# A change to a kernel

A Trainium2 kernel in Tile for eight cores. Each change is traced through the code before it is run; then its result is given, and at the end why.

## The inputs

From the reference program:

~~~python
D_MODEL = 1024
BATCH = 1
SEQ = 1024
DEPTH = 1
CHUNK = 64
D_MIX = D_MODEL
SB_HEADS = 8
SB_HEAD_DIM = 64
D_SB = SB_HEADS * SB_HEAD_DIM
CONV_GROUPS = 8
D_CONV = D_MIX - D_SB
CONV_WIDTH = 3
Q_BLOCK = 128
D_IN_PROJ = 3 * D_SB + 3 * D_CONV
PEER_HEADS = 8
N_KEYS = 128
N_EXPERTS = N_KEYS * N_KEYS
D_KEY = 256
D_HALF = D_KEY // 2
TOPK_HALF = 16
TOPK = 16
TOKEN_BLOCK = 128
EPS = 1e-6
kernel_name = "hymba_stickbreak_shortconv_peer_block"
_drawn_inputs = setup_float32
def setup_float32(seed: int = 0) -> dict:
    key = jax.random.key(0)
    ks = jax.random.split(key, 16)
    f32 = jnp.float32
    def gain(k, n):
        return (1.0 + 0.02 * jax.random.normal(k, (DEPTH, n))).astype(f32)
    return {
        "x": jax.random.normal(ks[0], (BATCH, SEQ, D_MODEL), f32),
        "norm1_g": gain(ks[1], D_MODEL),
        "w_in": jax.random.normal(ks[2], (DEPTH, D_MODEL, D_IN_PROJ), f32) * D_MODEL ** -0.5,
        "q_norm_g": gain(ks[3], SB_HEAD_DIM),
        "k_norm_g": gain(ks[4], SB_HEAD_DIM),
        "conv_w": jax.random.normal(ks[5], (DEPTH, CONV_WIDTH, D_CONV), f32) * CONV_WIDTH ** -0.5,
        "sb_out_g": gain(ks[6], D_SB),
        "conv_out_g": gain(ks[7], D_CONV),
        "w_out": jax.random.normal(ks[8], (DEPTH, D_MIX, D_MODEL), f32) * D_MIX ** -0.5,
        "norm2_g": gain(ks[9], D_MODEL),
        "peer_w_q": jax.random.normal(ks[10], (DEPTH, D_MODEL, PEER_HEADS * D_KEY), f32) * D_MODEL ** -0.5,
        "peer_sub_keys": jax.random.normal(ks[11], (DEPTH, 2, N_KEYS, D_HALF), f32) * D_HALF ** -0.5,
        "peer_u": jax.random.normal(ks[12], (DEPTH, N_EXPERTS, D_MODEL), f32) * D_MODEL ** -0.5,
        "peer_v": jax.random.normal(ks[13], (DEPTH, N_EXPERTS, D_MODEL), f32) * 0.5,
    }
def setup_float32(seed=0):
    import zlib
    import numpy as np
    out = dict(_drawn_inputs(seed))
    spreads = {}
    factors = {'q_norm_g': 11.161,
     'k_norm_g': 15.521,
     'conv_out_g': 2.81,
     'sb_out_g': 5.178,
     'norm2_g': 3.55}
    for name, (base, spread) in spreads.items():
        noise = np.random.default_rng([zlib.crc32(name.encode()), seed]).standard_normal(out[name].shape)
        drawn = base * np.exp(spread * noise) if base else spread * noise
        out[name] = __import__('jax').numpy.asarray(drawn.astype(out[name].dtype))
    for name, factor in factors.items():
        out[name] = (out[name] * factor).astype(out[name].dtype)
    return out
def setup_inputs():
    return {k: jnp.asarray(v).astype(jnp.bfloat16) for k, v in setup_float32(0).items()}
~~~

## The kernel

This version passes the check below.

~~~python
from concourse import mybir, bass
AF = mybir.ActivationFunctionType
OP = mybir.AluOpType
AX = mybir.AxisListType
BF = mybir.dt.bfloat16
F16 = mybir.dt.float16
F32 = mybir.dt.float32
I32 = mybir.dt.int32
GROUPS = [list(range(8))]
EPS = 1e-6
KB = 1024
NH = 2
TH = 512
TO = 64
BIG = 1.0e30
def input_shard_spec():
    cores = ("core_a", "core_b", "hbm")
    return {"peer_u": (None, cores, None), "peer_v": (None, cores, None)}
def kernel(tc, ins, outs):
    nc = tc.nc
    pid = nc.sync.partition_id()
    pida = nc.scalar.partition_id()
    x = ins["x"][0]
    out = outs[0][0]
    E = mybir.EngineType
    big_cm = tc.sbuf_pool(name="big", bufs=1)
    nrm_cm = tc.sbuf_pool(name="nrm", bufs=1)
    ps_cm = tc.psum_pool(name="ps", bufs=8)
    with big_cm as big, nrm_cm as nrm, ps_cm as psp:
        def bt(shape, dt, off, name):
            return big.tile(shape, dt, name=name, offset=off)
        turn = {}
        def rt(shape, dt, offs, name):
            turn[name] = turn.get(name, -1) + 1
            return bt(shape, dt, offs[turn[name] % len(offs)], name)
        def ps(shape=(128, 512), dt=F32, name="b", tag="b"):
            return psp.tile(list(shape), dt, name=name, tag=tag, bufs=3 if tag == "u" else 5)
        def bcast(dst, src, **kw):
            with tc.collective(replica_groups=GROUPS, shared_outs=[dst], sems=1) as cc:
                (r,) = cc.sems
                inc = cc.remote_dma_broadcast_einops(dst, src, remote_sem=r, **kw)
                cc.wait_inc(r, inc, acquire=[dst])
        g1t = nrm.tile([8, 128], BF, name="g1t")
        nc.scalar.dma_start(out=g1t[:], in_=ins["norm1_g"][0].rearrange("(a p) -> a p", p=128))
        xT = bt([128, 8, 1024], BF, 112 * KB, "xT")
        wraw = bt([128, 6, 8, 64], BF, 144 * KB, "wraw")
        wi = ins["w_in"][0].rearrange("(a p) (g c) -> p a g c", p=128, g=6)
        def load_x(n, d):
            nc.sync.dma_start_transpose(out=xT[:, d:d + 2, n * 512:(n + 1) * 512], in_=x[n * 512:(n + 1) * 512, d * 128:(d + 2) * 128])
        for i in range(6):
            nc.scalar.dma_start(out=wraw[:, i], in_=wi[:, :, i, bass.ds(pida * 64, 64)])
            if i < 4:
                load_x(0, 2 * i)
        pidp = nc.gpsimd.partition_id()
        gt = nrm.tile([31, 128], BF, name="gt")
        nc.vector.memset(gt[:], 0.0)
        nc.gpsimd.dma_start(out=gt[16:17, 0:64], in_=ins["q_norm_g"][:, :])
        nc.gpsimd.dma_start(out=gt[17:18, 0:64], in_=ins["k_norm_g"][:, :])
        nc.gpsimd.dma_start(out=gt[28:31, 0:64], in_=ins["conv_w"][0][:, bass.ds(pidp * 64, 64)])
        nc.gpsimd.dma_start(out=gt[0:8, :], in_=ins["norm2_g"][0].rearrange("(a p) -> a p", p=128))
        nc.gpsimd.dma_start(out=gt[8:16, 0:64], in_=ins["sb_out_g"][0].rearrange("(a p) -> a p", p=64))
        nc.gpsimd.dma_start(out=gt[8:16, 64:128], in_=ins["conv_out_g"][0].rearrange("(a p) -> a p", p=64))
        for d in range(0, 8, 2):
            load_x(1, d)
        UT = [bt([128, 8, 1024], BF, 16 * KB * e, f"UT{e}") for e in range(2)]
        def load_u(e, d):
            nc.sync.dma_start_transpose(out=UT[e][:, d:d + 2, :],
                                        in_=ins["peer_u"][0][e * 1024:(e + 1) * 1024, d * 128:(d + 2) * 128])
        wout = bt([128, 8, 1024], BF, 32 * KB, "wout")
        for d in range(0, 8, 2):
            load_u(0, d)
        kT = nrm.tile([128, 2, 128], BF, name="keysT")
        for j in range(2):
            nc.sync.dma_start_transpose(out=kT[:, j, :], in_=ins["peer_sub_keys"][0, j])
        for r in range(0, 8, 4):
            for half in range(2):
                nc.sync.dma_start(out=wout[half * 64:half * 64 + 64, r:r + 4],
                                  in_=ins["w_out"][0][half * 512 + r * 64:half * 512 + (r + 4) * 64, :].rearrange("(r p) d -> p r d", p=64))
        xoT = []
        for h in range(NH):
            t = bt([128, 8, TO], BF, (144 + h) * KB, f"xoT{h}")
            nc.sync.dma_start(out=t[:], in_=xT[:, :, bass.ds(pid * TO + h * TH, TO)])
            xoT.append(t)
        wq = nrm.tile([128, 8, 256], BF, name="wq")
        ones = nrm.tile([128, 128], BF, name="ones")
        nc.vector.memset(ones[:], 1.0)
        blk = nrm.tile([128, 128], BF, name="blk")
        nc.vector.memset(blk[:], 0.0)
        nc.vector.memset(blk[0:64, 0:64], 1.0)
        nc.vector.memset(blk[64:128, 64:128], 1.0)
        idb = nrm.tile([128, 128], BF, name="idb")
        nc.gpsimd.affine_select(out=idb[:], in_=ones[:], pattern=[[1, 128]], base=0,
                                channel_multiplier=-1, compare_op=OP.is_equal, fill=0.0)
        tri = nrm.tile([128, 128], BF, name="tri")
        nc.gpsimd.affine_select(out=tri[:], in_=ones[:], pattern=[[-1, 128]], base=0,
                                channel_multiplier=1, compare_op=OP.is_gt, fill=0.0)
        hid = nrm.tile([128, 128], BF, name="hid")
        nc.gpsimd.tensor_tensor(hid[:], tri[:], idb[:], op=OP.add)
        nc.gpsimd.tensor_scalar(hid[:], hid[:], -BIG, None, op0=OP.mult)
        idf = nrm.tile([128, 128], F32, name="idf")
        nc.gpsimd.tensor_copy(idf[:], idb[:])
        iot = nrm.tile([128, 128], I32, name="iot")
        nc.gpsimd.iota(iot[:], pattern=[[1, 128]], base=0, channel_multiplier=0)
        iotc = nrm.tile([128, 50], I32, name="iotc")
        segs = []
        off = 0
        for a in range(8):
            nb = 16 // (a + 1)
            segs.append((a, off, nb))
            nc.gpsimd.iota(iotc[:, off:off + nb], pattern=[[1, nb]], base=a * 16, channel_multiplier=0)
            off += nb
        nc.gpsimd.iota(iotc[:, off:off + 8], pattern=[[16, 8]], base=8 * 16, channel_multiplier=0)
        tail_off = off
        iotm = nrm.tile([128, 128, 16], BF, name="iotm")
        nc.gpsimd.tensor_copy(iotm[:], iot[:].unsqueeze(2).to_broadcast([128, 128, 16]))
        sel = nrm.tile([128, 4, 128], BF, name="sel")
        nc.gpsimd.memset(sel[:], 0.0)
        def fill_sel():
            nc.vector.tensor_reduce(out=sel[:, 0, 0:16], in_=idb[:].rearrange("p (r i) -> p i r", i=16), axis=AX.X, op=OP.max)
            for m in range(1, 4):
                nc.vector.tensor_copy(sel[:, m, 32 * m:32 * m + 16], sel[:, 0, 0:16])
        epsc = nrm.tile([128, 1], F32, name="epsc")
        nc.vector.memset(epsc[:], EPS)
        pre = nrm.tile([128, 1], F32, name="pre")
        nc.scalar.activation(pre[:], epsc[:], AF.Sqrt)
        warm = ps(name="warm", tag="u")
        N2 = [slice(0, 512), slice(512, 1024)]
        pj = [[ps(name=f"pj{g}{n}", tag="b" if n == 0 else "u") for n in range(2)] for g in range(3)]
        pcs = ps([128, 2, 4, 4], F32, name="pc")
        pc = [pcs[:, 0], pcs[:, 1]]
        wg = [bt([128, 8, 128], F16, (64 + 2 * g) * KB, f"wg{g}") for g in range(3)]
        sq = [bt([128, 1024], BF, (80 + 2 * d) * KB, f"sq{d}") for d in range(8)]
        g1c = nrm.tile([128, 8], F32, name="g1c")
        gc = nrm.tile([128, 31], F32, name="gc")
        gqk = nrm.tile([128, 1], F32, name="gqk")
        def project_one(n, d, g):
            nc.tensor.matmul(pj[g][n][:], wg[g][:, d, :], xT[:, d, N2[n]], start=(d == 0), stop=(d == 7))
        def project(n, d):
            for g in range(3):
                project_one(n, d, g)
        def column_squares(n):
            step = 2 - n
            for j in range(4):
                for d in range(step - 1, 8, step):
                    c = n * 512 + j * 128
                    nc.tensor.matmul(pc[n][:, j, 0:1], sq[d][:, c:c + 128], ones[:, 0:1], start=(d == step - 1), stop=(d == 7))
        def square_x(n, d):
            nc.vector.tensor_tensor(sq[d][:, N2[n]], xT[:, d, N2[n]], xT[:, d, N2[n]], op=OP.mult)
        def load_phase():
            for _ in range(6):
                nc.tensor.matmul(warm[:], ones[:], ones[:, 0:1].to_broadcast([128, 512]), start=True, stop=True)
            g1p = ps([128, 8], BF, "g1p", "b")
            nc.tensor.transpose(g1p[:], g1t[:], idb[0:8, 0:8])
            nc.vector.tensor_copy(g1c[:], g1p[:])
            for i in range(6):
                nc.vector.tensor_tensor(wg[i // 2][:, :, (i % 2) * 64:(i % 2) * 64 + 64], wraw[:, i],
                                        g1c[:].unsqueeze(2).to_broadcast([128, 8, 64]), op=OP.mult)
                if 1 <= i <= 4:
                    for d in (2 * i - 2, 2 * i - 1):
                        square_x(0, d)
                    nc.vector.tensor_tensor(sq[d][:, 0:512], sq[d][:, 0:512], sq[d - 1][:, 0:512], op=OP.add)
            for d in range(8):
                project_one(0, d, 0)
            column_squares(0)
        def gains():
            gp = ps([128, 31], BF, "gp")
            nc.tensor.transpose(gp[:], gt[:], idb[0:31, 0:31])
            nc.vector.tensor_copy(gc[:], gp[:])
            nc.vector.scalar_tensor_tensor(gqk[0:64], gc[0:64, 16:17], 8.0, gc[0:64, 17:18], op0=OP.mult, op1=OP.mult)
            nc.gpsimd.tensor_copy(gob[:], gc[:, 8:16].unsqueeze(2).to_broadcast([128, 8, TO]))
        def rsqrt(dst, xin, tmp):
            nc.vector.tensor_scalar(dst.bitcast(I32), xin.bitcast(I32), -0.5, float(0x5f3759df), op0=OP.mult, op1=OP.add)
            for _ in range(2):
                nc.vector.scalar_tensor_tensor(tmp, dst, -0.5, xin, op0=OP.mult, op1=OP.mult)
                nc.vector.tensor_tensor(tmp, tmp, dst, op=OP.mult)
                nc.vector.scalar_tensor_tensor(dst, tmp, 1.5, dst, op0=OP.add, op1=OP.mult)
        H = slice(64, 128)
        L = slice(0, 64)
        f = []
        for n in range(2):
            o4 = 48 * KB + 8 * KB * n
            f.append(dict(
                sqk=bt([128, 512], BF, (182 + n) * KB, f"sqk{n}"),
                rr=nrm.tile([128, 3, 4], F32, name=f"rr{n}"),
                rk=nrm.tile([128, 4], F32, name=f"rk{n}"),
                wide=bt([128, 4, 2, 64], F32, o4, f"wide{n}"),
                qf=bt([64, 512], F32, o4 + 2 * KB, f"qf{n}"),
                iv=bt([64, 512], F32, o4 + 4 * KB, f"iv{n}"),
                iv2=bt([64, 512], F32, o4 + 6 * KB, f"ivq{n}"),
                q=bt([64, 512], F16, (176 + n) * KB, f"qT{n}"),
                k=bt([64, 512], F16, (178 + n) * KB, f"kN{n}"),
                vx=bt([128, 512], BF, (180 + n) * KB, f"vx{n}"),
                bc=bt([128, 512], BF, (150 + n) * KB, f"bc{n}"),
                v=bt([128, 4, 64], BF, 72 * KB + 512 * n, f"vs{n}"),
                u0=bt([128, 512], F32, 160 * KB + 8 * KB * n, f"u0{n}"),
                u=bt([128, 514], F32, 162 * KB + 8 * KB * n, f"uu{n}"),
                y=bt([128, 512], F32, 164 * KB + 8 * KB * n + 512, f"y{n}"),
                mixed=bt([128, TH], BF, (73 + n) * KB, f"mixed{n}")))
        mixed = [f[n]["mixed"] for n in range(2)]
        def squares(n):
            t = f[n]
            nc.scalar.activation(t["sqk"][:], pj[0][n][:], AF.Square)
            for j in range(4):
                nc.tensor.matmul(pc[n][:, j, 1:3], t["sqk"][:, j * 128:(j + 1) * 128], blk[:, 0:128:64], start=True, stop=True)
        def evac_k(n):
            nc.vector.tensor_copy(f[n]["k"][:], pj[0][n][H])
        def evac_vbc(n):
            nc.scalar.copy(f[n]["vx"][:], pj[1][n][:])
            nc.scalar.copy(f[n]["bc"][:], pj[2][n][:])
            nc.gpsimd.tensor_tensor(f[n]["u0"][L], f[n]["vx"][H], f[n]["bc"][H], op=OP.mult)
        def evac_q(n):
            nc.scalar.activation(f[n]["qf"][:], pj[0][n][L], AF.Identity, scale=gqk[L])
        def norms(n):
            t = f[n]
            rr = t["rr"]
            rx = rr if n == 0 else nrm.tile([128, 3, 4], F32, name="rx")
            nc.vector.tensor_scalar(rx[:, 0], pc[n][:, :, 0], 1.0 / 1024, EPS, op0=OP.mult, op1=OP.add)
            for i in (1, 2):
                nc.vector.scalar_tensor_tensor(rx[:, i], rx[:, 0], 64 * EPS, pc[n][:, :, i], op0=OP.mult, op1=OP.add)
            if n == 0:
                nc.scalar.activation(rr[:], rr[:], AF.Sqrt)
                nc.vector.reciprocal(rr[:], rr[:])
                nc.scalar.activation(pre[:], epsc[:], AF.Softplus)
            else:
                rs = nrm.tile([128, 3, 4], F32, name="rs")
                rsqrt(rr[:], rx[:], rs[:])
            nc.vector.tensor_copy(t["wide"][:], rr[:, 0:2].rearrange("p i j -> p j i").unsqueeze(3).to_broadcast([128, 4, 2, 64]))
            nc.vector.tensor_scalar(t["rk"][:], rr[:, 2], -1.0, None, op0=OP.mult)
        def scaled(n):
            t = f[n]
            wide = t["wide"]
            row = ps(name="row")
            for j in range(4):
                nc.tensor.matmul(row[:, j * 128:(j + 1) * 128], wide[:, j].rearrange("p i c -> p (i c)"), idf[:], start=True, stop=True)
            nc.vector.tensor_tensor(t["q"][:], t["qf"][:], row[H], op=OP.mult)
            nc.scalar.copy(t["iv"][:], row[L])
            nc.scalar.activation(t["iv2"][:], row[L], AF.Square)
        def evac_v(n):
            t = f[n]
            vp = ps([128, 4, 64], BF, "vp")
            for j in range(4):
                nc.tensor.transpose(vp[:, j, :], t["vx"][L, j * 128:(j + 1) * 128], idb[0:64, 0:64])
            nc.vector.tensor_tensor(t["v"][:], vp[:], t["rr"][:, 0].unsqueeze(2).to_broadcast([128, 4, 64]), op=OP.mult)
        def conv_a(n):
            t = f[n]
            u = t["u"]
            nc.gpsimd.tensor_tensor(u[L, 2:514], t["u0"][L], t["iv2"][:], op=OP.mult)
            if n == 0:
                nc.gpsimd.memset(u[L, 0:2], 0.0)
            else:
                nc.gpsimd.tensor_copy(u[L, 0:2], f[0]["u"][L, 512:514])
            nc.gpsimd.tensor_scalar(t["y"][L], u[L, 2:514], gc[L, 30:31], None, op0=OP.mult)
            nc.gpsimd.tensor_tensor(t["u0"][L], t["bc"][L], t["iv"][:], op=OP.mult)
        def conv_tap(n, w):
            t = f[n]
            u, y = t["u"], t["y"]
            nc.vector.scalar_tensor_tensor(y[L], u[L, w:512 + w], gc[L, 28 + w:29 + w], y[L], op0=OP.mult, op1=OP.add)
        def conv_out(n):
            t = f[n]
            nc.vector.tensor_tensor(t["mixed"][H, :], t["y"][L], t["u0"][L], op=OP.mult)
        l2 = [bt([128, 512], F32, (96 + 2 * j) * KB, f"l2{j}") for j in range(8)]
        at = [dict(S=None, z={}, cols={}, a={}, o=None) for _ in range(2)]
        def att_z(q, j):
            A = at[q]
            c0 = max(0, 128 * j - 512 * q)
            N = 512 - c0
            A["cols"][j] = (c0, N)
            diag = j >= 4 * q
            z = ps(name="z")
            nc.tensor.matmul(z[:, :N], f[j // 4]["k"][:, (j % 4) * 128:(j % 4) * 128 + 128], f[q]["q"][:, c0:512],
                             start=True, stop=not diag)
            if diag:
                nc.tensor.matmul(z[:, 0:128], idb[:], hid[:], start=False, stop=True)
            A["z"][j] = z
        def att_step(q, j):
            A = at[q]
            c0, N = A["cols"][j]
            z, S = A["z"][j], A["S"]
            sp = rt([128, 512], F16, [128 * KB, 129 * KB, 75 * KB, 76 * KB], "sp")
            nc.scalar.activation(sp[:, c0:512], z[:, :N], AF.Softplus, scale=f[j // 4]["rr"][:, 2, j % 4:j % 4 + 1])
            nc.scalar.activation(l2[j][:, :N], z[:, :N], AF.Softplus, scale=f[j // 4]["rk"][:, j % 4:j % 4 + 1])
            C = ps(name="C")
            nc.tensor.matmul(C[:, :N], tri[:], sp[:, c0:512], start=True, stop=(S is None))
            if S is not None:
                c0p = A["c0p"]
                nc.tensor.matmul(C[:, c0p - c0:N], ones[:], S[:, c0p:512], start=False, stop=True)
            if j > 0:
                S2 = rt([128, 512], BF, [131 * KB, 132 * KB, 133 * KB], "S")
                if S is None:
                    nc.vector.tensor_copy(S2[:, c0:512], sp[:, c0:512])
                else:
                    if c0p > c0:
                        nc.vector.tensor_copy(S2[:, c0:c0p], sp[:, c0:c0p])
                    nc.vector.tensor_tensor(S2[:, c0p:512], sp[:, c0p:512], S[:, c0p:512], op=OP.add)
                A["S"] = S2
                A["c0p"] = c0
            nc.vector.tensor_tensor(l2[j][:, :N], l2[j][:, :N], C[:, :N], op=OP.add)
        def att_exp(q, j):
            A = at[q]
            c0, N = A["cols"][j]
            a = rt([128, 512], BF, [134 * KB, 135 * KB, 130 * KB, 77 * KB], "a")
            nc.scalar.activation(a[:, c0:512], l2[j][:, :N], AF.Exp, scale=-1.0)
            A["a"][j] = a
        def att_o(q, j):
            A = at[q]
            c0, N = A["cols"][j]
            if A["o"] is None:
                A["o"] = ps(name="o")
            nc.tensor.matmul(A["o"][0:64, c0:512], f[j // 4]["v"][:, j % 4, :], A["a"][j][:, c0:512], start=(j == 0), stop=(j == 4 * q + 3))
        def attend(q):
            nc.vector.tensor_copy(mixed[q][0:64, :], at[q]["o"][0:64, :])
        gob = nrm.tile([128, 8, TO], BF, name="gob")
        h2T = [bt([128, 8, 8, TO], BF, (64 + 8 * h) * KB, f"h2T{h}") for h in range(NH)]
        x1n = [bt([128, 1024], F32, (176 + 4 * h) * KB, f"x1n{h}") for h in range(NH)]
        x1q = bt([128, 8, 4, 32], F32, 184 * KB, "x1p")
        nc.gpsimd.memset(x1q[:], 0.0)
        x1p = [x1q, x1q]
        po = [{} for _ in range(NH)]
        def post_send(h):
            mr = bt([128, 8, TO], BF, 137 * KB, "mr")
            bcast(mr[:], mixed[h][:].rearrange("p (s t) -> p s t", s=8), rearrange="R p S t -> S p R t")
            po[h]["mr"] = mr
        def post_norm(h):
            mr = po[h]["mr"]
            msq = bt([128, 8, TO], BF, 138 * KB, "msq")
            nc.vector.tensor_tensor(msq[:], mr[:], mr[:], op=OP.mult)
            mp = ps(name="mp", tag="u" if h == 0 else "b")
            for r in range(8):
                nc.tensor.matmul(mp[:, :TO], blk[:], msq[:, r, :], start=(r == 0), stop=(r == 7))
            mg = bt([128, 8, TO], F16, 139 * KB, "mg")
            nc.vector.tensor_tensor(mg[:], mr[:], gob[:], op=OP.mult)
            mx = bt([128, TO], F32, 152 * KB, "mx")
            ms = bt([128, TO], F32, 152 * KB + 256, "ms")
            im = nrm.tile([128, TO], F32, name="im")
            nc.vector.tensor_scalar(mx[:], mp[:, :TO], 1.0 / 512, EPS, op0=OP.mult, op1=OP.add)
            rsqrt(im[:], mx[:], ms[:])
            mn = bt([128, 8, TO], F16, 136 * KB, "mn")
            nc.vector.tensor_tensor(mn[:], mg[:], im[:].unsqueeze(1).to_broadcast([128, 8, TO]), op=OP.mult)
            po[h]["mn"] = mn
        def post_out(h):
            mn = po[h]["mn"]
            xp = ps([128, 8, TO], F32, name="xp", tag="u" if h == 0 else "b")
            for d in range(8):
                for r in range(8):
                    nc.tensor.matmul(xp[:, d, :], wout[:, r, d * 128:(d + 1) * 128], mn[:, r, :], start=(r == 0), stop=(r == 7))
            po[h]["xp"] = xp
        def post_add(h):
            xp = po[h]["xp"]
            x1 = bt([128, 8, TO], F32, 140 * KB, "x1")
            xs = bt([128, 8, TO], BF, 142 * KB, "xs")
            for dd in (slice(0, 4), slice(4, 8)):
                nc.vector.tensor_tensor(x1[:, dd], xp[:, dd], xoT[h][:, dd], op=OP.add)
                nc.vector.tensor_tensor(xs[:, dd], x1[:, dd], x1[:, dd], op=OP.mult)
            np_ = ps(name="np", tag="u" if h == 0 else "b")
            for d in range(8):
                nc.tensor.matmul(np_[:, :TO], ones[:], xs[:, d, :], start=(d == 0), stop=(d == 7))
            xg = bt([128, 8, TO], F32, 112 * KB, "xg")
            nc.vector.tensor_tensor(xg[:], x1[:], gc[:, 0:8].unsqueeze(2).to_broadcast([128, 8, TO]), op=OP.mult)
            nx = bt([128, TO], F32, 152 * KB, "nx")
            ns = bt([128, TO], F32, 152 * KB + 256, "ns")
            iv2 = nrm.tile([128, TO], F32, name="iv2")
            nc.vector.tensor_scalar(nx[:], np_[:, :TO], 1.0 / 1024, EPS, op0=OP.mult, op1=OP.add)
            rsqrt(iv2[:], nx[:], ns[:])
            ho = bt([128, 8, TO], BF, 143 * KB, "ho")
            nc.vector.tensor_tensor(ho[:], xg[:], iv2[:].unsqueeze(1).to_broadcast([128, 8, TO]), op=OP.mult)
            nc.gpsimd.tensor_copy(x1p[h][:, :, :, 0:16], x1[:].rearrange("p d (m i) -> p d m i", m=4))
            bcast(h2T[h][:], ho[:], repeat="R p a t -> S p R a t")
        def x1_natural(h):
            for n in range(2):
                xt = ps([128, 4, 128], F32, name="xt")
                for d in range(4):
                    nc.tensor.transpose(xt[:, d, :], x1p[h][:, n * 4 + d].rearrange("p m i -> p (m i)"), idf[:])
                nc.scalar.copy(x1n[h][:, N2[n]], xt[:].rearrange("p a b -> p (a b)"))
        prs = [None] * NH
        def router(h):
            qT = bt([128, 2, 512], F16, 144 * KB, "qT")
            enc = bt([128, 4, 2, 128], I32, 146 * KB, "enc")
            cand = bt([128, 4, 50], F32, 150 * KB, "cand")
            ra = bt([128, 4, 16, 16], BF, 151 * KB, "ra")
            rb = bt([128, 4, 16, 16], F32, 153 * KB, "rb")
            tmp = bt([128, 2, 128], F32, 157 * KB, "tmp")
            for m in range(2):
                qp = ps(name="qp")
                for d in range(8):
                    nc.tensor.matmul(qp[:], wq[:, d, m * 128:(m + 1) * 128], h2T[h][:, :, d, :], start=(d == 0), stop=(d == 7))
                nc.scalar.copy(qT[:, m, :], qp[:])
            vv = nrm.tile([128, 4, 2, 16], F32, name="vv")
            for t in range(4):
                spx = ps([128, 2, 128], F32, "spx")
                for j in range(2):
                    nc.tensor.matmul(spx[:, j, :], qT[:, j, t * 128:(t + 1) * 128], kT[:, j, :], start=True, stop=True)
                nc.vector.scalar_tensor_tensor(enc[:, t], spx[:].bitcast(I32), -128,
                                               iot[:].unsqueeze(1).to_broadcast([128, 2, 128]),
                                               op0=OP.bitwise_and, op1=OP.bitwise_or)
                for j in range(2):
                    ev = enc[:, t, j, :].bitcast(F32)
                    nc.vector.max(vv[:, t, j, 0:8], ev)
                    nc.vector.match_replace(tmp[:, j, :], vv[:, t, j, 0:8], ev, -3.0e38)
                    nc.vector.max(vv[:, t, j, 8:16], tmp[:, j, :])
            ii = nrm.tile([128, 4, 2, 16], I32, name="ii")
            nc.vector.tensor_scalar(ii[:], vv[:].bitcast(I32), 127, None, op0=OP.bitwise_and)
            ib = nrm.tile([128, 4, 2, 16], BF, name="ib")
            nc.vector.tensor_copy(ib[:], ii[:])
            for a, o, nb in segs:
                nc.vector.tensor_tensor(cand[:, :, o:o + nb], vv[:, :, 0, a:a + 1].to_broadcast([128, 4, nb]),
                                        vv[:, :, 1, 0:nb], op=OP.add)
            nc.vector.tensor_tensor(cand[:, :, tail_off:tail_off + 8], vv[:, :, 0, 8:16],
                                    vv[:, :, 1, 0:1].to_broadcast([128, 4, 8]), op=OP.add)
            ci = cand[:].bitcast(I32)
            nc.vector.scalar_tensor_tensor(ci, ci, -256, iotc[:].unsqueeze(1).to_broadcast([128, 4, 50]),
                                           op0=OP.bitwise_and, op1=OP.bitwise_or)
            top = nrm.tile([128, 4, 16], F32, name="top")
            for t in range(4):
                nc.vector.max(top[:, t, 0:8], cand[:, t, :])
                nc.vector.match_replace(tmp[:, 0, 0:50], top[:, t, 0:8], cand[:, t, :], -3.0e38)
                nc.vector.max(top[:, t, 8:16], tmp[:, 0, 0:50])
            pk = nrm.tile([128, 3, 4, 16], F32, name="pk")
            pos = nrm.tile([128, 4, 16], I32, name="pos")
            posb = nrm.tile([128, 4, 16], BF, name="posb")
            for j in range(2):
                if j == 0:
                    nc.vector.tensor_scalar(pos[:], top[:].bitcast(I32), 240, 4, op0=OP.bitwise_and, op1=OP.logical_shift_right)
                else:
                    nc.vector.tensor_scalar(pos[:], top[:].bitcast(I32), 15, None, op0=OP.bitwise_and)
                nc.vector.tensor_copy(posb[:], pos[:])
                for t in range(4):
                    nc.vector.tensor_tensor(ra[:, t], posb[:, t].unsqueeze(1).to_broadcast([128, 16, 16]),
                                            iotm[:, 0:16, :], op=OP.is_equal)
                    nc.vector.tensor_tensor(rb[:, t], ra[:, t], ib[:, t, j, :].unsqueeze(2).to_broadcast([128, 16, 16]), op=OP.mult)
                    nc.vector.tensor_reduce(out=pk[:, j, t, :], in_=rb[:, t].rearrange("p a k -> p k a"), axis=AX.X, op=OP.add)
            ex = nrm.tile([128, 4, 16], F32, name="ex")
            sm = nrm.tile([128, 4], F32, name="sm")
            nc.vector.tensor_tensor(ex[:], top[:], top[:, :, 0:1].to_broadcast([128, 4, 16]), op=OP.subtract)
            nc.scalar.activation(ex[:], ex[:], AF.Exp)
            nc.vector.tensor_reduce(out=sm[:], in_=ex[:], axis=AX.X, op=OP.add)
            nc.vector.reciprocal(sm[:], sm[:])
            nc.vector.tensor_tensor(pk[:, 2], ex[:], sm[:].unsqueeze(2).to_broadcast([128, 4, 16]), op=OP.mult)
            pkb = nrm.tile([128, 3, 4, 16], BF, name="pkb")
            nc.vector.tensor_copy(pkb[:], pk[:])
            pr = bt([16, 8, 3, TO], BF, 146 * KB, "prsend")
            for j in range(3):
                pp = ps([16, 512], BF, "pp")
                for t in range(4):
                    nc.tensor.transpose(pp[:, t * 128:(t + 1) * 128], pkb[:, j, t, :], idb[:])
                nc.scalar.copy(pr[:, :, j, :], pp[:].rearrange("k (s t) -> k s t", s=8))
            pb = nrm.tile([128, 3, TO], BF, name="pb", bufs=2)
            bcast(pb[:], pr[:], rearrange="R k S j t -> S (R k) j t")
            return pb
        Gr = [bt([128, 8, 16, TO], BF, (128 + 16 * h) * KB, f"Gr{h}") for h in range(NH)]
        def gates(h, pb):
            Gs = bt([128, 8, 16, TO], BF, 112 * KB, "Gs")
            gv = Gs[:].rearrange("p c i t -> p t (c i)")
            for c in range(TO // 16):
                ts = slice(c * 16, c * 16 + 16)
                A = bt([128, 128, 16], BF, (160 + 8 * (c % 2)) * KB, "ohA")
                B = bt([128, 128, 16], BF, (164 + 8 * (c % 2)) * KB, "ohB")
                nc.vector.tensor_tensor(A[:], iotm[:], pb[:, 0, ts].unsqueeze(1).to_broadcast([128, 128, 16]), op=OP.is_equal)
                nc.vector.tensor_tensor(B[:], iotm[:], pb[:, 1, ts].unsqueeze(1).to_broadcast([128, 128, 16]), op=OP.is_equal)
                nc.vector.tensor_tensor(B[:], B[:], pb[:, 2, ts].unsqueeze(1).to_broadcast([128, 128, 16]), op=OP.mult)
                for t4 in range(4):
                    g = ps([128, 4, 128], F32, "g")
                    for i in range(4):
                        t = t4 * 4 + i
                        nc.tensor.matmul(g[:, i, :], B[:, :, t], A[:, :, t], start=True, stop=True)
                    nc.scalar.copy(gv[:, c * 16 + t4 * 4:c * 16 + t4 * 4 + 4, :], g[:])
            bcast(Gr[h][:], Gs[:], rearrange="R p S i t -> S p R i t")
        W = [[bt([128, TH], BF, (80 + 16 * h + i) * KB, f"W{h}_{i}") for i in range(16)] for h in range(NH)]
        def up(h):
            for i in range(16):
                u = ps(name="u", tag="u")
                for d in range(8):
                    nc.tensor.matmul(u[:], UT[i // 8][:, d, (i % 8) * 128:(i % 8 + 1) * 128],
                                     h2T[h][:, :, d, :].rearrange("p r (m t) -> p m r t", t=16), start=(d == 0), stop=(d == 7))
                nc.scalar.activation(W[h][i][:], u[:], AF.Gelu)
        def weigh(h):
            for i in range(16):
                wv = W[h][i][:].rearrange("p (m r t) -> p m r t", m=4, r=8)
                nc.vector.tensor_tensor(wv, wv, Gr[h][:, :, i, :].rearrange("p r (m t) -> p m r t", t=16), op=OP.mult)
        def part_tile(h, m):
            return bt([128, 1024], BF, (64 + 2 * m) * KB, f"part{h}{m}")
        def down(h, m, V, part):
            for n in range(2):
                yp = ps(name=f"yp{n}", tag="u")
                for i in range(16):
                    nc.tensor.matmul(yp[:], W[h][i][:, m * 128:(m + 1) * 128], V[i // 4][:, i % 4, N2[n]],
                                     start=(i == 0), stop=(i == 15))
                if n == 0:
                    nc.scalar.copy(part[:, N2[n]], yp[:])
                else:
                    nc.vector.tensor_copy(part[:, N2[n]], yp[:])
        def total(h, m, rcv, fin):
            q = slice(32 * m, 32 * m + 16)
            for n in range(2):
                fp = ps(name="fp")
                nc.tensor.matmul(fp[:], sel[:, m, :], rcv[:, N2[n]], start=True, stop=True)
                nc.vector.tensor_tensor(fin[q, N2[n]], fp[q, :], x1n[h][q, N2[n]], op=OP.add)
        def store(h, m, fall):
            q = slice(32 * m, 32 * m + 16)
            nc.sync.dma_start(out=out[h * TH:(h + 1) * TH, :].rearrange("(r k p) d -> p k r d", p=16, k=4)[:, m], in_=fall[q])
        with tc.manual_schedule(engines={E.Activation, E.DVE, E.PE, E.Pool}):
            load_phase()
            for d in range(8):
                project_one(0, d, 1)
            squares(0)
            for d in range(8):
                project_one(0, d, 2)
            evac_k(0)
            norms(0)
            evac_vbc(0)
            gains()
            evac_q(0)
            scaled(0)
            evac_v(0)
            conv_a(0)
            for d in range(3):
                project(1, d)
                square_x(1, d)
            for j in (3, 2, 1, 0):
                att_z(0, j)
            for j in (3, 2, 1, 0):
                att_step(0, j)
                if j:
                    project(1, 6 - j)
                    square_x(1, 6 - j)
                if j == 1:
                    for d in (6, 7):
                        project(1, d)
                        square_x(1, d)
                    column_squares(1)
                    conv_tap(0, 1)
            conv_tap(0, 0)
            conv_out(0)
            squares(1)
            for j in (3, 2, 1, 0):
                att_exp(0, j)
            norms(1)
            for j in (0, 1, 2, 3):
                att_o(0, j)
            attend(0)
            evac_q(1)
            evac_k(1)
            evac_vbc(1)
            post_send(0)
            for d in range(0, 8, 2):
                load_u(1, d)
            scaled(1)
            evac_v(1)
            for j in (7, 6, 5, 4):
                att_z(1, j)
            att_step(1, 7)
            post_norm(0)
            att_step(1, 6)
            post_out(0)
            att_step(1, 5)
            att_step(1, 4)
            post_add(0)
        nc.sync.dma_start(out=wq[:], in_=ins["peer_w_q"][0].rearrange("(a p) c -> p a c", p=128)[:, :, bass.ds(pid * 256, 256)])
        with tc.manual_schedule(engines={E.Activation}):
            for j in (3, 2, 1, 0):
                att_z(1, j)
            for j in (3, 2, 1, 0):
                att_step(1, j)
            conv_a(1)
            for j in range(8):
                att_exp(1, j)
                att_o(1, j)
            conv_tap(1, 1)
            conv_tap(1, 0)
            conv_out(1)
            attend(1)
        x1_natural(0)
        post_send(1)
        post_norm(1)
        post_out(1)
        post_add(1)
        x1_natural(1)
        V = [bt([128, 4, 1024], BF, (32 + 8 * q) * KB, f"V{q}") for q in range(4)]
        vsrc = ins["peer_v"][0].rearrange("(g p) d -> p g d", p=128)
        for q in range(16):
            nc.sync.dma_start(out=V[q // 4][:, q % 4], in_=vsrc[:, q])
        fill_sel()
        pb0 = router(0)
        gates(0, pb0)
        up(0)
        pb1 = router(1)
        gates(1, pb1)
        up(1)
        weigh(0)
        weigh(1)
        part0 = bt([128, 4, 1024], BF, 64 * KB, "part0")
        rcv0 = bt([128, 4, 1024], BF, 72 * KB, "rcv0")
        for m in range(4):
            down(0, m, V, part0[:, m])
        bcast(rcv0[:], part0[:], rearrange="R (S i) m d -> S (R i) m d")
        fin0 = bt([128, 1024], BF, 16 * KB, "fin0")
        fall0 = bt([128, 8, 1024], BF, 0, "fall0")
        parts = [bt([128, 1024], BF, (18 + 2 * m) * KB, f"part1{m}") for m in range(4)]
        rcvs = [bt([128, 1024], BF, (112 + 2 * m) * KB, f"rcv1{m}") for m in range(4)]
        fins = [bt([128, 1024], BF, (120 + 2 * m) * KB, f"fin1{m}") for m in range(4)]
        fall1 = bt([128, 8, 1024], BF, 144 * KB, "fall1")
        def finish(m):
            q = slice(32 * m, 32 * m + 16)
            total(1, m, rcvs[m], fins[m])
            bcast(fall1[q], fins[m][q], repeat="R p d -> S p R d")
            store(1, m, fall1)
        for m in range(4):
            down(1, m, V, parts[m])
            bcast(rcvs[m][:], parts[m][:], rearrange="R (S i) d -> S (R i) d")
            if m == 0:
                for n in range(2):
                    fp = ps(name="fp")
                    for k in range(4):
                        nc.tensor.matmul(fp[:], sel[:, k, :], rcv0[:, k, N2[n]], start=(k == 0), stop=(k == 3))
                    nc.vector.tensor_tensor(fin0[:, N2[n]], fp[:], x1n[0][:, N2[n]], op=OP.add)
                bcast(fall0[:], fin0[:], repeat="R p d -> S p R d")
                for k in range(4):
                    store(0, k, fall0)
            else:
                finish(m - 1)
        finish(3)
~~~

## The check

Each version is built for the chip and then run in the instruction-level simulator with its race detector on. The run must end, and the outputs must be finite and agree with the reference within bounds. A version can fail by a data race, a semaphore race, a deadlock, NaN or inf, wrong values, a read of memory that it has not written, or a refusal by the build. The simulator fills memory that was never written with NaN and refuses most reads of bytes that still belong to an earlier tile. Tile gives a tile its slot at its first write; tiles of one tag take their slots in the order in which the code first writes them, while other ready work may be reordered; a deadlock over slots is found when the kernel is built.

## Change 1, to the kernel above

~~~diff
--- before.py
+++ after.py
@@ -139,13 +139,13 @@
             for g in range(3):
                 project_one(n, d, g)
         def column_squares(n):
-            step = 2 - n
+            ds = (1, 3, 5, 6, 7) if n == 0 else range(8)
             for j in range(4):
-                for d in range(step - 1, 8, step):
+                for d in ds:
                     c = n * 512 + j * 128
-                    nc.tensor.matmul(pc[n][:, j, 0:1], sq[d][:, c:c + 128], ones[:, 0:1], start=(d == step - 1), stop=(d == 7))
-        def square_x(n, d):
-            nc.vector.tensor_tensor(sq[d][:, N2[n]], xT[:, d, N2[n]], xT[:, d, N2[n]], op=OP.mult)
+                    nc.tensor.matmul(pc[n][:, j, 0:1], sq[d][:, c:c + 128], ones[:, 0:1], start=(d == ds[0]), stop=(d == 7))
+        def square_x(n, d, eng=None):
+            (eng or nc.vector).tensor_tensor(sq[d][:, N2[n]], xT[:, d, N2[n]], xT[:, d, N2[n]], op=OP.mult)
         def load_phase():
             for _ in range(6):
                 nc.tensor.matmul(warm[:], ones[:], ones[:, 0:1].to_broadcast([128, 512]), start=True, stop=True)
@@ -155,13 +155,14 @@
             for i in range(6):
                 nc.vector.tensor_tensor(wg[i // 2][:, :, (i % 2) * 64:(i % 2) * 64 + 64], wraw[:, i],
                                         g1c[:].unsqueeze(2).to_broadcast([128, 8, 64]), op=OP.mult)
-                if 1 <= i <= 4:
+                if 1 <= i <= 3:
                     for d in (2 * i - 2, 2 * i - 1):
                         square_x(0, d)
                     nc.vector.tensor_tensor(sq[d][:, 0:512], sq[d][:, 0:512], sq[d - 1][:, 0:512], op=OP.add)
             for d in range(8):
                 project_one(0, d, 0)
-            column_squares(0)
+            for d in (6, 7):
+                nc.scalar.activation(sq[d][:, N2[0]], xT[:, d, N2[0]], AF.Square)
         def gains():
             gp = ps([128, 31], BF, "gp")
             nc.tensor.transpose(gp[:], gt[:], idb[0:31, 0:31])
@@ -200,12 +201,15 @@
         def squares(n):
             t = f[n]
             nc.scalar.activation(t["sqk"][:], pj[0][n][:], AF.Square)
+        def pc_squares(n):
+            t = f[n]
             for j in range(4):
                 nc.tensor.matmul(pc[n][:, j, 1:3], t["sqk"][:, j * 128:(j + 1) * 128], blk[:, 0:128:64], start=True, stop=True)
         def evac_k(n):
             nc.vector.tensor_copy(f[n]["k"][:], pj[0][n][H])
-        def evac_vbc(n):
+        def evac_x(n):
             nc.scalar.copy(f[n]["vx"][:], pj[1][n][:])
+        def evac_b(n):
             nc.scalar.copy(f[n]["bc"][:], pj[2][n][:])
             nc.gpsimd.tensor_tensor(f[n]["u0"][L], f[n]["vx"][H], f[n]["bc"][H], op=OP.mult)
         def evac_q(n):
@@ -233,8 +237,11 @@
             for j in range(4):
                 nc.tensor.matmul(row[:, j * 128:(j + 1) * 128], wide[:, j].rearrange("p i c -> p (i c)"), idf[:], start=True, stop=True)
             nc.vector.tensor_tensor(t["q"][:], t["qf"][:], row[H], op=OP.mult)
-            nc.scalar.copy(t["iv"][:], row[L])
-            nc.scalar.activation(t["iv2"][:], row[L], AF.Square)
+            t["row"] = row
+        def scaled_iv(n):
+            t = f[n]
+            nc.scalar.copy(t["iv"][:], t["row"][L])
+            nc.scalar.activation(t["iv2"][:], t["iv"][:], AF.Square)
         def evac_v(n):
             t = f[n]
             vp = ps([128, 4, 64], BF, "vp")
@@ -497,65 +504,73 @@
         def store(h, m, fall):
             q = slice(32 * m, 32 * m + 16)
             nc.sync.dma_start(out=out[h * TH:(h + 1) * TH, :].rearrange("(r k p) d -> p k r d", p=16, k=4)[:, m], in_=fall[q])
-        with tc.manual_schedule(engines={E.Activation, E.DVE, E.PE, E.Pool}):
+        with tc.manual_schedule(engines={E.Activation, E.DVE, E.PE, E.Pool, E.SP}):
             load_phase()
             for d in range(8):
+                square_x(1, d, nc.gpsimd)
+            squares(0)
+            gains()
+            column_squares(0)
+            pc_squares(0)
+            evac_q(0)
+            norms(0)
+            evac_k(0)
+            for d in range(8):
                 project_one(0, d, 1)
-            squares(0)
+            evac_x(0)
+            scaled(0)
+            evac_v(0)
+            for j in (3, 2, 1, 0):
+                att_z(0, j)
             for d in range(8):
                 project_one(0, d, 2)
-            evac_k(0)
-            norms(0)
-            evac_vbc(0)
-            gains()
-            evac_q(0)
-            scaled(0)
-            evac_v(0)
+            att_step(0, 3)
+            evac_b(0)
+            project(1, 0)
+            att_step(0, 2)
+            scaled_iv(0)
             conv_a(0)
-            for d in range(3):
+            project(1, 1)
+            project(1, 2)
+            att_step(0, 1)
+            project(1, 3)
+            project(1, 4)
+            att_step(0, 0)
+            for d in (5, 6, 7):
                 project(1, d)
-                square_x(1, d)
-            for j in (3, 2, 1, 0):
-                att_z(0, j)
-            for j in (3, 2, 1, 0):
-                att_step(0, j)
-                if j:
-                    project(1, 6 - j)
-                    square_x(1, 6 - j)
-                if j == 1:
-                    for d in (6, 7):
-                        project(1, d)
-                        square_x(1, d)
-                    column_squares(1)
-                    conv_tap(0, 1)
+            squares(1)
+            column_squares(1)
+            conv_tap(0, 1)
             conv_tap(0, 0)
-            conv_out(0)
-            squares(1)
             for j in (3, 2, 1, 0):
                 att_exp(0, j)
-            norms(1)
+            conv_out(0)
             for j in (0, 1, 2, 3):
                 att_o(0, j)
+            pc_squares(1)
             attend(0)
             evac_q(1)
-            evac_k(1)
-            evac_vbc(1)
             post_send(0)
             for d in range(0, 8, 2):
                 load_u(1, d)
+            norms(1)
+            evac_k(1)
+            evac_x(1)
             scaled(1)
             evac_v(1)
             for j in (7, 6, 5, 4):
                 att_z(1, j)
+            post_norm(0)
             att_step(1, 7)
-            post_norm(0)
             att_step(1, 6)
             post_out(0)
             att_step(1, 5)
             att_step(1, 4)
             post_add(0)
-        nc.sync.dma_start(out=wq[:], in_=ins["peer_w_q"][0].rearrange("(a p) c -> p a c", p=128)[:, :, bass.ds(pid * 256, 256)])
-        with tc.manual_schedule(engines={E.Activation}):
+            nc.sync.dma_start(out=wq[:], in_=ins["peer_w_q"][0].rearrange("(a p) c -> p a c", p=128)[:, :, bass.ds(pid * 256, 256)])
+        with tc.manual_schedule(engines={E.Activation, E.DVE, E.Pool}):
+            evac_b(1)
+            scaled_iv(1)
             for j in (3, 2, 1, 0):
                 att_z(1, j)
             for j in (3, 2, 1, 0):
@@ -576,8 +591,9 @@
         x1_natural(1)
         V = [bt([128, 4, 1024], BF, (32 + 8 * q) * KB, f"V{q}") for q in range(4)]
         vsrc = ins["peer_v"][0].rearrange("(g p) d -> p g d", p=128)
-        for q in range(16):
-            nc.sync.dma_start(out=V[q // 4][:, q % 4], in_=vsrc[:, q])
+        with tc.manual_schedule(engines={E.SP}):
+            for q in range(16):
+                nc.sync.dma_start(out=V[q // 4][:, q % 4], in_=vsrc[:, q])
         fill_sel()
         pb0 = router(0)
         gates(0, pb0)
~~~

### Trace

1. Hunks in order.
 - `column_squares`: chunk list `ds = (1, 3, 5, 6, 7)` for n=0, `range(8)` for n=1; touches `pcs` column 0, `sq[d]`.
 - `square_x`: optional engine argument.
 - `load_phase`: DVE squares only d=0..5; ACT squares d=6,7; `column_squares(0)` moves out.
 - `squares` splits off `pc_squares`; `evac_vbc` splits into `evac_x` and `evac_b`.
 - `scaled` keeps only the `q` product; the reads of `row[L]` move to `scaled_iv`; `iv2` squares SBUF `iv`.
 - Schedule: E.SP joins the first manual region, and the order changes on PE, ACT, DVE and Pool, with PSUM tag "b" (5 bufs) and "u" (3 bufs). `wq` moves inside the region; the second region gains DVE and Pool and starts with `evac_b(1)`, `scaled_iv(1)`.
 - V loads go under a manual SP schedule.

2. Squares for n=0. Do five chunks still sum all eight? The DVE loop at i=1 puts d=0+1 into `sq[1]`, i=2 puts 2+3 into `sq[3]`, i=3 puts 4+5 into `sq[5]`. ACT writes `sq[6][:, 0:512]` and `sq[7][:, 0:512]`. The list 1,3,5,6,7 covers each once. `start=(d == ds[0])` is d=1, `stop` is d=7. For n=1, `range(8)[0]` is 0, so start is d=0. For each j one group runs to its end before the next starts, and the later starts clear bits but not data, as the Trainium skill's PSUM page states. Column 0 and columns 1:3 belong to finished groups. This closes.

3. GpSimd for `square_x(1, d, nc.gpsimd)`: operands `sq[d]` and `xT` are SBUF bf16, so the no-PSUM rule is met. All eight d of n=1 are written before `column_squares(1)`, which reads `sq[d][:, 512:1024]`. Legal and complete.

4. Gains order. `evac_q(0)` reads `gqk[L]`, written in `gains()`, which now precedes it. `evac_q(0)` reads `pj[0][0]`, written in `load_phase`. `norms(0)` reads `pc[0]` columns 0..2, written by `column_squares(0)` and `pc_squares(0)` just before. `evac_v(0)` reads `rr` and `vx`, both earlier. No unwritten read here.

5. `scaled_iv`: `iv` is copied from `t["row"][L]` and then squared from SBUF. Values are the same. The effect that remains is lifetime: `row`, tag "b" by default, stays live until ACT reaches `scaled_iv`. Question: does the tag still have room?

6. Tag "b" has five slots: `bufs=3 if tag == "u" else 5`. First writes on PE in code order, with PE, ACT and DVE all in the manual list:
 - `g1p`, read only by the `g1c` copy;
 - `pj00` (`project_one(0, d, 0)`);
 - `gp`, read only by the `gc` copy;
 - `pcs` (`column_squares(0)`), still read by `norms(1)`, so live throughout this stretch;
 - `pj10` (`project_one(0, d, 1)`), five slots in all;
 - `row` (`scaled(0)`), into a slot freed by `g1p` or another tile done by then;
 - `vp`, freed by the `v` product.
 After `evac_x(0)`, `pj10` is done; after `squares(0)`, `evac_q(0)` and `evac_k(0)`, `pj00` is done. Once these finish, the live tiles are `pcs` and `row`: three slots can be had.

7. Next on PE: `for j in (3, 2, 1, 0): att_z(0, j)`, four `z` tiles of tag "b". z3, z2 and z1 take the three free slots. The tag is then full: `pcs`, `row`, z3, z2, z1. z0 must wait for a release. Which one can come? ACT order after `evac_x(0)` (the copies of `scaled` are gone, and `evac_v` has no ACT work) is:
 - `att_step(0, 3)`: two Softplus on z3;
 - `evac_b(0)`: `nc.scalar.copy(f[n]["bc"][:], pj[2][n][:])`;
 - `att_step(0, 2)`: two Softplus on z2;
 - `scaled_iv(0)`: reads `row`.
 The two Softplus on z3 need only z3, `rr`, `rk` and the `sp` and `l2` buffers, all available. They run, z3 is released, and z0 gets its slot. So this first shortage resolves.

8. Next on PE: `for d in range(8): project_one(0, d, 2)`. Its output `pj20` is `pj[2][0]`, tag "b" because n == 0, first written here, so it needs a slot now. The tag holds `pcs`, `row`, z2, z1, z0: five of five. Each holder's last reader:
 - z2: `att_step(0, 2)` on ACT, which comes after `evac_b(0)` on ACT;
 - z1, z0: `att_step(0, 1)` and `att_step(0, 0)`, later still;
 - `row`: `scaled_iv(0)`, after `att_step(0, 2)` on ACT;
 - `pcs`: `norms(1)`, much later.
 `evac_b(0)` is the copy of `pj[2][0]`, the very tile that PE cannot write. So PE waits for a slot, ACT waits for PE, and every release lies behind ACT's wait. That is a cycle.

9. Is there a way out of the cycle?
 - Could z0 or a `C` step aside? `C` of `att_step(0, 3)` is written after `pj20` on PE, so it neither helps nor takes a slot earlier.
 - Could ACT run `att_step(0, 2)` before `evac_b(0)`? E.Activation is in the manual list, and the code places `evac_b(0)` first.
 - Could PE write `pj20` ahead of z0? Tiles of one tag are first written in code order, z0 first; E.PE is in the list too.
 - Could "u" lend a slot? `row`, `z`, `pc` and `pj20` all carry tag "b"; `u` is a separate tag of three, taken by `warm` and then `pj01`, `pj11`, `pj21`.
 - Could `row` end earlier? Its DVE read is only `row[H]` in `scaled`; `t["row"][L]` is still to be read.
 No exit appears.

10. Count against the passing code, to test the same method. There `pj20` is written before `scaled(0)` and freed by `evac_vbc(0)`; `row` is freed by the ACT copy and Square within `scaled`. At the four `att_z` calls only `pcs` is live, so 1 + 4 = 5 fits exactly. The first `C` then takes z3's slot after its Softplus pair, with no ACT instruction depending on a later PE write in between. The change adds `row` and `pj20` to that moment: the need becomes 1 + 1 + 4 + 1 = 7, with one slot (z3's) returned, thus 6 against 5. The model agrees with the passing version and fails the new one.

11. Remaining places, briefly.
 - `evac_b(1)` in the second region reads `pj[2][1]` (tag "u") after `post_norm(0)`, `post_out(0)` and `post_add(0)`, which write `mp`, `xp` and `np_` in tag "u". Live u tiles there: `pj21` holds one, `pj01` and `pj11` are done after `evac_q(1)`, `evac_k(1)` and `evac_x(1)`. Two slots remain for `mp`, `xp` and `np_` in turn, so no second cycle appears.
 - `row` for n=1 lives across `att_z(1, 7..4)`: `pcs` is done after `norms(1)`, so `row` plus four z is five. `C` then takes z7's slot after its Softplus pair; tight but passable at that point.
 - V loads in manual SP order keep code order; no new bytes.

12. Weighing. The arithmetic of the squares, the operand placements and the new reads all hold. The fault met first is the slot cycle on tag "b" at `project_one(0, 0, 2)`: five holders, each freed only behind `evac_b(0)`, which waits for that matmul. It follows from the fixed PE and ACT orders rather than timing, so it is certain on every schedule. The forecast is a deadlock, found when the kernel is built.

Verdict before the run: it deadlocks (chance of passing: 4 in 100).

### Result

The version deadlocked.

~~~text
concourse.bass_interp.DeadlockException: Deadlock detected!
Tile pj20_194 (needed by I-409, InstMatmult from kernel.py::137) is waiting for a slot of tag 'b' of pool 'ps' (bufs=5); all of that tag's slots are held by pc_196, row_385, z_400, z_403, z_406.
Tile V0_992 (needed by I-998, InstDMACopy from kernel.py::596) is waiting for a slot of tag 'offset=32768 bytes=8192 bufs=1 align_bytes=32' of pool 'big' (bufs=1); live tiles on the bytes of that tag's free slots: wout_137.
If the tiles on a line above must be live at the same time, raise bufs= for their tag or give some of them another tag.
If tiles on the same bytes must be live at the same time, give one of them other bytes, for example with offset= or a larger ring window.
Core 0, ins I-410, InstMatmult from kernel.py::137 deadlocked waiting for instruction I-409, InstMatmult from kernel.py::137 to start in instruction I-410
Core 0, ins I-411, InstMatmult from kernel.py::137 deadlocked waiting for instruction I-410, InstMatmult from kernel.py::137 to start in instruction I-411
Core 0, ins I-421, InstMatmult from kernel.py::290 deadlocked waiting for instruction I-416, InstMatmult from kernel.py::137 to start in instruction I-421
Core 0, ins I-421, InstMatmult from kernel.py::290 deadlocked waiting for instruction I-409, InstMatmult from kernel.py::137 to start in instruction I-421
Core 0, ins I-424, InstTensorTensor from kernel.py::304 deadlocked waiting for instruction I-421, InstMatmult from kernels/tile_
~~~

## Trying a fix

Step 8 found this cycle: `pj20_194` (I-409) needs tag 'b', whose five slots hold `pc_196`, `row_385`, `z_400`, `z_403`, `z_406`. One holder must come after `pj20`: writing z0 last leaves z3's slot for it. The `V0_992` line concerns another pool and follows from the stall.

~~~diff
--- before.py
+++ after.py
@@ -521,8 +521,9 @@
             scaled(0)
             evac_v(0)
-            for j in (3, 2, 1, 0):
+            for j in (3, 2, 1):
                 att_z(0, j)
             for d in range(8):
                 project_one(0, d, 2)
+            att_z(0, 0)
             att_step(0, 3)
             evac_b(0)
~~~

`pcs`, `row`, z3, z2 and z1 fill five slots. The Softplus pair on z3 frees one for `pj20`; `evac_b(0)` frees it for z0; z2's pair frees one for the first `C`. None of these releases waits for a later PE write. For n=1, `row` plus four z is again five, with z7 released before `C`. The remaining risk is an ordering fault across the regions that the first deadlock hid. Chance of passing: 85 in 100.

The patched version passed the check.

The pass confirms that the count on tag "b" closes and that the `V0_992` wait did not outlive the stall. It does not show how the program behaves on a chip, where it was not run. The sentence "One holder must come after `pj20`" in the try is false: freeing `row` before the z tiles would also leave a slot. The patch cures the fault, but z0's matmul no longer precedes the eight `project_one(0, d, 2)` calls. The code shows no second place to mend.

## Why change 1 failed

The rule that decides the case comes from the code's manual order and `bufs=5`, together with the message: when all slots of its tag are held, a new PSUM tile needs a holder whose last access, read or write, does not wait, through the order of an engine or through data, for the new tile to be written. Before the change `pj20` was written ahead of `row` and the z tiles and was freed by `evac_vbc(0)`, and `row` was freed inside `scaled(0)`.

On a chip. The build stops while the instructions are being ordered, so no program exists and nothing reaches a chip.

The trace in hindsight. The forecast was right, and by the cause the message gives. Steps 6 to 8 decided it, and they hold.

Step 10 holds. It does not mention that the passing kernel runs `project(1, d)` for three d before the `att_z` calls, but `pj[g][1]` has tag "u", so the count of tag "b" stands.

Step 11 agrees with the code: `norms(1)` frees `pcs`, `row` and the four z tiles make five, and `C` for j=7 then takes z7's slot. The first build stopped before it could settle that stretch; the patched version leaves those lines as they were and passes, so no second cycle lay there.

To carry over. When a change reorders manually scheduled engines or delays the last read of a PSUM tile, list the live tiles of its tag at each first write. Where they fill its slots, check that some holder's last access, read or write, can run before the new tile is written: no instruction ahead of it on an ordered engine, and none that it depends on, may need the new tile.
